# Transformer trunk with four gated mixers, output projection and MLP

A Trainium2 kernel in Tile, and a series of changes to it. Each change is traced through the code, then its result is given.

The kernel normalises the input, runs pooling, spatial and recurrent mixers, gates their four branches, projects the sum and applies an MLP with a final norm, mostly on blocks of 128 channels by 512 tokens. The operands of the large products are split into a `float32r` high part and a remainder; TensorE multiplies the parts into PSUM banks of the tags `mm` and `sm`, four slots each, which `bank` hands out in turn. ScalarE and VectorE evacuate and combine the blocks, the sync queue moves weights and spilled blocks, and gates, branch outputs and residuals wait in DRAM tiles. SBUF pools open and close in stages from the left and the right, with scratch blocks in the `st` tag of seven, later six, slots. Semaphores come from the recorded reads and writes of each tile, and a tile takes its slot at its first write.

## The inputs

The reference program's inputs, by name, type and shape:

~~~text
x: float32 [1, 1024, 1024]
c: float32 [1, 1024]
positions: int32 [1, 1024]
norm1_g: float32 [1, 1024]
norm2_g: float32 [1, 1024]
ada_w: float32 [1, 1024, 6144]
ada_b: float32 [1, 6144]
w_in: float32 [1, 1024, 9736]
dn_conv_w: float32 [1, 4, 1536]
dn_a_log: float32 [1, 4]
dn_dt_bias: float32 [1, 4]
dn_norm_g: float32 [1, 128]
pool_w: float32 [1, 4, 128, 128]
pool_scale: float32 [1, 512]
sg_ln_g: float32 [1, 512]
sg_ln_b: float32 [1, 512]
sg_w: float32 [1, 4, 128, 128]
sg_b: float32 [1, 4, 128]
ret_gn_g: float32 [1, 512]
w_br_dn: float32 [1, 512, 1024]
w_br_pool: float32 [1, 512, 1024]
w_br_sg: float32 [1, 512, 1024]
w_br_ret: float32 [1, 512, 1024]
w_out: float32 [1, 1024, 1024]
mlp_w1: float32 [1, 1024, 4096]
mlp_w2: float32 [1, 4096, 1024]
final_g: float32 [1024]
~~~

## The kernel

This version passes the check below. Parts that the changes do not touch are left out, as marked.

~~~python
import math
from contextlib import ExitStack
import numpy as np
import concourse.bass as bass
import concourse.tile as tile
from concourse import bass_utils, mybir
FP32 = mybir.dt.float32
FR = mybir.dt.float32r
I32 = mybir.dt.int32
AF = mybir.ActivationFunctionType
ALU = mybir.AluOpType
P = 128
D = 1024
T = 1024
NB = 8
NH = 4
EPS = 1e-6
WINDOWS = (2, 4, 8, 16)
DQ, DK, DV, DZ, PL, SU, SV, RQ, RK, RV, RG, GT = 0, 4, 8, 12, 16, 20, 24, 28, 32, 36, 40, 44
C_TRI, C_GT, C_ID, C_SUM, C_DEC, C_XI, C_ZETA, C_INV, C_SGN, C_CNT, C_T0, C_EPS, NCST = (
    0, 128, 256, 384, 400, 912, 1424, 1428, 1429, 1430, 1494, 1750, 1754)
R_N1, R_N2, R_FG, R_AB, R_CONV, R_DNG, R_PS, R_LG, R_LB, R_RGN, R_C, NPRM = (
# ... lines 23 to 52 left out
def layout(x, c, positions, norm1_g, norm2_g, ada_w, ada_b, w_in, dn_conv_w, dn_a_log,
           dn_dt_bias, dn_norm_g, pool_w, pool_scale, sg_ln_g, sg_ln_b, sg_w, sg_b, ret_gn_g,
           w_br_dn, w_br_pool, w_br_sg, w_br_ret, w_out, mlp_w1, mlp_w2, final_g):
    A = {k: np.asarray(v) for k, v in locals().items()}
# ... lines 57 to 87 left out
class Trunk:
    def __init__(self, ctx, tc, A, out, dbg=None, stop=None):
        self.ctx, self.tc, self.nc, self.A, self.out = ctx, tc, tc.nc, A, out
        self.dbg = dbg or {}
        self.stop = stop
        self.pre, self.plw = [], []
        self.lg = constants()[1]
    def split(self, raw, hi, lo, eng=None):
        nc = self.nc
        nc.scalar.copy(out=hi, in_=raw)
        (eng or nc.vector).tensor_tensor(out=lo, in0=raw, in1=hi.bitcast(FP32), op=ALU.subtract)
    def wload(self, src, eng=None):
        raw = self.wp.tile([P, 1024], FP32, tag="raw", name="raw", bufs=2)
        self.nc.sync.dma_start(out=raw, in_=src)
        hi = self.wp.tile([P, 1024], FR, tag="whi", name="whi", bufs=2)
        lo = self.wp.tile([P, 1024], FR, tag="wlo", name="wlo", bufs=2)
        self.split(raw, hi, lo, eng)
        return hi, lo
    def mm3(self, ps, wh, wl, rh, rl):
        n = len(wh)
        i = 0
        for k in range(n):
            for a, b in ((wh[k], rh[k]), (wh[k], rl[k]), (wl[k], rh[k])):
                self.nc.tensor.matmul(out=ps, lhsT=a, rhs=b, start=(i == 0), stop=(i == 3 * n - 1))
                i += 1
    def psm(self):
        return self.pp.tile([P, 512], FP32, tag="mm", name="mm", bufs=4)
    def pss(self):
        return self.pp.tile([P, 512], FP32, tag="sm", name="sm", bufs=4)
    def inproj(self, t, evac, w=None, halves=(0, 1), psum=None):
        wh, wl = w or self.wload(self.A["wt"][t])
        blk = lambda w: [w[:, k * P:(k + 1) * P] for k in range(NB)]
        for hf in halves:
            ps = (psum or self.psm)()
            self.mm3(ps, blk(wh), blk(wl), [self.hh[hf][:, k] for k in range(NB)],
                     [self.hl[hf][:, k] for k in range(NB)])
            evac(hf, ps)
    def cond_rows(self, pool):
        nc = self.nc
        row = self.wp.tile([P, D], FP32, tag="raw", name="crow", bufs=2)
        nc.sync.dma_start(out=row[0:1], in_=self.A["crow"])
        cond = pool.tile([P, D + 64], FP32, name="cond")
        for i in range(2):
            ps = self.pss()
            nc.tensor.matmul(out=ps, lhsT=self.one[0:1], rhs=row[0:1, i * 512:(i + 1) * 512], start=True, stop=True)
            nc.scalar.activation(out=cond[:, i * 512:(i + 1) * 512], in_=ps, func=AF.Silu)
        return cond
    def ada_dot(self, j, w, cond, junk, init, out):
        return self.nc.vector.tensor_tensor_reduce(out=junk, in0=w, in1=cond, scale=1.0, scalar=init, op0=ALU.mult,
                                            op1=ALU.add, accum_out=out)
# ... lines 138 to 147 left out
    def norm_block(self, x, rs, a, b, hi, lo, pool, tag, bufs):
        nc = self.nc
        t = pool.tile([P, 512], FP32, tag=tag, name="nt", bufs=bufs)
        nc.vector.scalar_tensor_tensor(out=t, in0=x, scalar=a, in1=rs, op0=ALU.mult, op1=ALU.mult)
        nc.scalar.activation(out=hi, in_=t, func=AF.Identity, bias=b)
        nc.vector.scalar_tensor_tensor(out=lo, in0=t, scalar=b, in1=hi.bitcast(FP32), op0=ALU.add, op1=ALU.subtract)
    def rms(self, ss, out, fast=False):
        nc = self.nc
        if fast:
            nc.scalar.activation(out=out, in_=ss, func=AF.Ln, bias=self.eps, scale=1.0 / D)
            self.tc.keep_in_program_order(nc.scalar.activation(out=out, in_=out, func=AF.Exp, scale=-0.5))
            return
        nc.scalar.activation(out=out, in_=ss, func=AF.Sqrt, bias=self.eps, scale=1.0 / D)
        for i in range(0, out.shape[1], P):
            nc.vector.reciprocal(out=out[:, i:i + P], in_=out[:, i:i + P])
    def start(self):
        nc, A = self.nc, self.A
        cp = self.cp
        self.cst = self.cq.tile([P, NCST], FP32, name="cst")
        self.prm = cp.tile([P, NPRM], FP32, name="prm")
        self.rowb = self.cq.tile([P, 520], FP32, name="rowb")
        self.one = cp.tile([P, P], FP32, name="one")
        self.eps = cp.tile([P, 1], FP32, name="eps")
        nc.gpsimd.memset(self.one, 1.0)
        nc.gpsimd.memset(self.eps, EPS)
        nc.sync.dma_start(out=self.prm, in_=A["prm"])
        cs = self.cst
        self.tri = cs[:, C_TRI:C_TRI + P]
        self.ident = cs[:, C_ID:C_ID + P]
        self.gtr = cp.tile([P, P], FR, name="gtr")
        self.oner = cp.tile([P, 1], FR, name="oner")
        self.modc = cp.tile([P, 48], FP32, name="modc")
        self.a1 = cp.tile([P, 8], FP32, name="a1")
        self.hh = [self.bp.tile([P, NB, 512], FR, tag="h", name="hh", bufs=4) for _ in range(2)]
        self.hl = [self.bp.tile([P, NB, 512], FR, tag="h", name="hl", bufs=4) for _ in range(2)]
        with self.tc.tile_pool(name="st", bufs=1, reuse_waits="tile") as st:
            self.tc.keep_in_program_order(nc.scalar.preload_act_table_set("silu_and_others"))
            cond = self.cond_rows(st)
            self.tc.keep_in_program_order(nc.scalar.preload_act_table_set("natural_log_exp_and_others"))
            xt, rs = {}, {}
            def load_x(hf, ks=range(NB)):
                for k in ks:
                    xt[hf, k] = st.tile([P, 512], FP32, tag="xt", name="xt", bufs=9)
                    nc.sync.dma_start(out=xt[hf, k], in_=A["xT"][k, :, hf * 512:(hf + 1) * 512])
            def stats(hf):
                ps = self.pss()
                ss = st.tile([P, 512], FP32, tag="ss", name="ss", bufs=1)
                for k in range(NB):
                    sq = ss if k == 0 else st.tile([P, 512], FP32, tag="sq", name="sq", bufs=2)
                    nc.scalar.activation(out=sq, in_=xt[hf, k], func=AF.Square)
                    if k:
                        nc.vector.tensor_tensor(out=ss, in0=ss, in1=sq, op=ALU.add)
                rs[hf] = st.tile([P, 512], FP32, tag="rs", name="rs", bufs=1)
# ... lines 201 to 203 left out
            def make_h(hf, k):
                x, a, b = xt[hf, k], self.a1[:, k:k + 1], self.modc[:, k:k + 1]
                hi, lo = self.hh[hf][:, k], self.hl[hf][:, k]
                (nc.vector if hf and k % 2 else nc.gpsimd).tensor_tensor(out=x, in0=x, in1=rs[hf], op=ALU.mult)
                t = st.tile([P, 512], FP32, tag="hf", name="hf", bufs=2)
                nc.scalar.activation(out=hi, in_=x, func=AF.Identity, scale=a, bias=b)
                if hf:
                    nc.vector.tensor_scalar(out=t, in0=x, scalar1=a, scalar2=b, op0=ALU.mult, op1=ALU.add)
                    nc.sync.dma_start(out=self.hd[k], in_=t)
                else:
                    nc.scalar.activation(out=t, in_=x, func=AF.Identity, scale=a, bias=b)
                nc.vector.tensor_tensor(out=lo, in0=t, in1=hi.bitcast(FP32), op=ALU.subtract)
            def load_w(t, eng):
                raw = self.wp.tile([P, 1024], FP32, tag="raw", name="raw", bufs=2)
                nc.sync.dma_start(out=raw, in_=A["wt"][t])
                if t % 2 == 0:
                    self.pair = [self.s4.tile([P, 2048], FR, tag=n, name=n, bufs=2) for n in ("plh", "pll")]
# ... lines 221 to 226 left out
            def coef(k):
                for j in (8 + k, k):
                    w = st.tile([P, D], FP32, tag="adaw", name="adaw", bufs=4)
# ... lines 230 to 248 left out
            ps = self.ps4 = [self.s4.tile([P, T], FP32, tag="p", name="p", bufs=4) for _ in range(4)]
            self.us = {(g, 0): self.s4.tile([P, 512], FP32, tag="u", name="u", bufs=4) for g in range(4)}
            def half(hf):
                for g in range(4):
                    self.inproj(PL + g, lambda hf, q, p=ps[g]: nc.scalar.copy(out=p[:, hf * 512:(hf + 1) * 512], in_=q),
                                self.plw[g], (hf,))
            later = []
            for g in range(2):
                self.su(g, (0,), sw[g], self.pss, later)
            half(0)
            stats(1)
# ... lines 260 to 265 left out
            self.wba = cp.tile([P, 8, 8], FP32, name="wba")
            self.tk = cp.tile([P, 8, 8], FP32, name="tk")
            nc.sync.dma_start(out=self.wba, in_=A["wba"].rearrange("p (k c) -> p k c", k=8))
            nc.vector.tensor_copy(out=self.gtr, in_=cs[:, C_GT:C_GT + P])
            nc.vector.tensor_copy(out=self.oner, in_=self.one[:, 0:1])
            for k in range(NB):
                make_h(1, k)
            half(1)
    def su(self, g, halves, w=None, psum=None, later=None):
        def evac(hf, ps):
            gelu = lambda: self.nc.scalar.activation(out=self.us[g, hf], in_=ps, func=AF.Gelu)
            gelu() if later is None else later.append(gelu)
        self.inproj(SU + g, evac, w, halves, psum)
    def spatial(self, sp):
        nc, A = self.nc, self.A
        if True:
            v = sp.tile([P, NB, 512], FP32, name="sv")
            wm = sp.tile([P, 4, P], FP32, name="sgw")
            nc.sync.dma_start(out=wm, in_=A["sgw"].rearrange("p (g t) -> p g t", g=4))
            nc.vector.tensor_tensor(out=wm, in0=wm, in1=self.tri.unsqueeze(1).broadcast_to([P, 4, P]), op=ALU.mult)
            prs = self.pss()
            nc.tensor.matmul(out=prs, lhsT=self.one, rhs=wm.rearrange("p g t -> p (g t)"), start=True, stop=True)
            bg = sp.tile([P, 4, P], FP32, name="bg")
# ... lines 289 to 292 left out
            for ch in range(2):
                n = 264 - 8 * ch
                wh, wl = [self.s4.tile([P, 8 * n], FR, tag=t, name="sv", bufs=2).rearrange("p (k c) -> p k c", k=NB)
# ... lines 296 to 300 left out
                for j in range(2):
                    raw = self.wp.tile([P, 1024], FP32, tag="raw", name="raw", bufs=2)
# ... lines 303 to 314 left out
            mv = sp.tile([P, NB, 2], FP32, name="mv")
            for tt in range(NB):
                stt = sp.tile([P, 6], FP32, tag="bst", name="bst", bufs=2)
                nc.vector.bn_stats(out=stt, in_=v[:, tt])
                nc.vector.bn_aggr(out=mv[:, tt], in_=stt)
            rstd = sp.tile([P, NB], FP32, name="rstd")
# ... lines 321 to 325 left out
            for hf in range(2):
                for g in range(4):
                    if hf:
                        self.us[g, 1] = self.s4.tile([P, 512], FP32, tag="u", name="u", bufs=4)
# ... lines 330 to 335 left out
                    m = sp.tile([P, 512], FP32, tag="m", name="m", bufs=2)
# ... lines 337 to 342 left out
    def pooling(self, sp):
        nc, A = self.nc, self.A
        if True:
            pw = sp.tile([P, 4, P], FP32, name="pw")
            nc.sync.dma_start(out=pw, in_=A["pw"].rearrange("p (g t) -> p g t", g=4))
            for g, win in enumerate(WINDOWS):
                p = self.ps4[g]
                s, w = p, 1
                while w < win:
                    s2 = sp.tile([P, T], FP32, tag="s", name="s", bufs=2)
# ... lines 353 to 355 left out
                e = sp.tile([P, 16], FP32, tag="e", name="e", bufs=2)
# ... lines 357 to 368 left out
    def proj(self, t, evac):
# ... lines 370 to 372 left out
        for hf in range(2):
# ... lines 374 to 384 left out
            yield
    def run(self, gen, hooks=None, steps=None, per=2):
        hooks = hooks or {}
        for n, _ in enumerate(gen):
            if n in hooks:
                hooks[n]()
            if steps is not None and n % per == per - 1:
                next(steps, None)
    def fill(self, n):
        while n and self.fillers:
            try:
                next(self.fillers[0])
                n -= 1
            except StopIteration:
                self.fillers.pop(0)
    def drain(self):
        self.fill(1 << 30)
# ... lines 402 to 409 left out
    def dn_prepare(self):
        nc, mp = self.nc, self.mp
        self.XX = mp.tile([P, NB, 64], FP32, name="XX")
        self.Yf, self.B1, self.TT = [mp.tile([P, NB, P], FP32, tag=n, name=n) for n in ("Yf", "B1", "TT")]
        for t in (self.XX, self.Yf, self.B1, self.TT):
            nc.gpsimd.memset(t, 0.0)
        self.Yf, self.B1 = [t[:, 0:4].rearrange("p a (b i) -> p (a b) i", b=2) for t in (self.Yf, self.B1)]
    def dn_scalars(self):
        nc, mp = self.nc, self.mp
        bl = self.tk.rearrange("p c m -> p m c")
        self.beta = mp.tile([P, 4, 8], FP32, name="beta")
        nc.scalar.activation(out=self.beta, in_=bl[:, 0:4], func=AF.Sigmoid)
        al = mp.tile([P, 4], FP32, name="al")
        nc.scalar.activation(out=al, in_=self.rowb[:, 512:516], func=AF.Exp)
        xx = mp.tile([P, 4, 8], FP32, name="xx")
        nc.vector.tensor_tensor(out=xx, in0=bl[:, 4:8], in1=self.rowb[:, 516:520].unsqueeze(2).broadcast_to([P, 4, 8]),
                                op=ALU.add)
        ab = mp.tile([P, 4, 8], FP32, name="ab")
# ... lines 428 to 431 left out
        a = mp.tile([P, 4, 8], FP32, name="a")
# ... lines 433 to 436 left out
        self.eg, self.ekl, self.egl = [mp.tile([P, 4, 8], FP32, name=n) for n in ("eg", "ekl", "egl")]
# ... lines 438 to 442 left out
        self.ngn = mp.tile([P, 4, 8], FP32, name="ngn")
        nc.vector.tensor_scalar_mul(out=self.ngn, in0=self.eg, scalar1=-1.0)
        self.ah = mp.tile([P, 4, 8], FR, name="ah")
        self.al = mp.tile([P, 4, 8], FR, name="alo")
        self.split(a, self.ah, self.al)
    def dn_proj(self, s, h):
# ... lines 449 to 451 left out
        def evac(hf, ps):
            if hf == 0:
                cv.append(mp.tile([P, T], FP32, tag="r4", name="raw4", bufs=3))
                cv.append(mp.tile([P, T], FP32, tag=("qT", "kT", "vT")[s], name="cv", bufs=(2, 2, 1)[s]))
            sl = slice(hf * 512, (hf + 1) * 512)
            nc.scalar.copy(out=cv[0][:, sl], in_=ps)
            nc.scalar.activation(out=cv[1][:, sl], in_=ps, func=AF.Copy, scale=w(3))
        def taps():
            for j in (2, 1, 0):
                d = 3 - j
                nc.vector.scalar_tensor_tensor(out=cv[1][:, d:], in0=cv[0][:, :T - d], scalar=w(j), in1=cv[1][:, d:],
                                               op0=ALU.mult, op1=ALU.add)
        def silu():
            i = nc.scalar.activation(out=cv[1], in_=cv[1], func=AF.Silu)
            if s == 0:
                self.tc.keep_in_program_order(i)
        return self.proj((DQ, DK, DV)[s] + h, evac), taps, silu, cv
    def gate_in(self, t):
        nc, mp = self.nc, self.mp
        z = mp.tile([P, T], FP32, tag="zT", name="zT", bufs=1)
        return z, self.proj(t, lambda hf, ps: nc.scalar.activation(out=z[:, hf * 512:(hf + 1) * 512], in_=ps,
                                                                   func=AF.Silu))
    def b4(self, ap):
        return ap.unsqueeze(2).broadcast_to([P, 4, P])
    def dn_decay(self, h):
# ... lines 477 to 480 left out
        for hf in range(2):
            c4 = slice(4 * hf, 4 * hf + 4)
            ath = mp.tile([P, 4, P], FR, tag="w5", name="ath", bufs=4)
            atl = mp.tile([P, 4, P], FR, tag="w5", name="atl", bufs=4)
# ... lines 485 to 490 left out
        for pe in pes:
            E = mp.tile([P, 4, P], FP32, tag="w5", name="E", bufs=4)
# ... lines 493 to 496 left out
    def dn_mix(self, h, q, kT, vT, Es):
        nc, mp = self.nc, self.mp
        sm = lambda n: mp.tile([P, 8], FP32, tag=n, name=n, bufs=2)
        kk, qq, bb, bk, nn, tmp = sm("kk"), sm("qq"), sm("bb"), sm("bk"), sm("nn"), sm("nt")
        kt = mp.tile([P, NB, P], FP32, tag="kt", name="kt", bufs=2)
        nv = mp.tile([P, NB, P], FP32, tag="vt", name="nv", bufs=2)
        N3 = mp.tile([P, NB, P], FP32, tag="N3", name="N3", bufs=2)
        Ab = mp.tile([P, NB, P], FP32, tag="Ab", name="Ab", bufs=2)
# ... lines 505 to 509 left out
        for c in range(NB):
            junk = mp.tile([P, P], FP32, tag="junk", name="junk", bufs=1)
# ... lines 512 to 514 left out
        q2 = mp.tile([P, T], FP32, tag="r4", name="q2", bufs=3)
# ... lines 516 to 547 left out
        for hf in range(2):
            sl = slice(hf * 512, (hf + 1) * 512)
            qs = [mp.tile([P, 512], FR, tag="w5", name=n, bufs=4) for n in ("qh", "ql")]
# ... lines 551 to 555 left out
        qd = self.dp.tile([1, T], FP32, tag="qd", name="qd", bufs=2)
        nc.sync.dma_start(out=qd, in_=q2[0:1])
        nc.sync.dma_start(out=qq, in_=qd.rearrange("o (c p) -> (o p) c", p=P))
        nr = mp.tile([P, 32, 32], FP32, tag="nr", name="nr")
        nd = self.dp.tile([4, 8, 32, 32], FP32, tag="nd", name="nd", bufs=2)
# ... lines 561 to 565 left out
    def dn_inverse(self, s):
        nc, mp = self.nc, self.mp
        N3, nr = s["N3"], s["nr"]
        tt = mp.tile([P, 32, 8], FP32, tag="tt", name="tt")
# ... lines 570 to 572 left out
        for j in range(31):
            m = 31 - j
            tmp = mp.tile([P, 31, 8], FP32, tag="ttm", name="ttm", bufs=1)
# ... lines 576 to 579 left out
        t2 = mp.tile([P, 8, 32], FP32, tag="t2", name="t2")
        nc.vector.tensor_copy(out=t2, in_=tt.rearrange("p i q -> p q i"))
        td = self.dp.tile([4, 8, 32, 32], FP32, tag="td", name="td", bufs=2)
        te = self.dp.tile([4, 8, 32, 32], FP32, tag="te", name="te", bufs=2)
# ... lines 584 to 593 left out
    def dn_levels(self, s):
        nc, mp = self.nc, self.mp
        N3, TT, XX, Yf = s["N3"], self.TT, self.XX, self.Yf
        def mm(n, lhsT, rhs, rows=P):
            ps = self.pss()
            for c in range(NB):
                nc.tensor.matmul(out=ps[:rows, c * n:(c + 1) * n], lhsT=lhsT(c), rhs=rhs(c), start=True, stop=True)
            return ps[:, :8 * n].rearrange("p (c i) -> p c i", c=8)
# ... lines 602 to 610 left out
        Y2 = mp.tile([P, NB, 64], FP32, tag="w5", name="Y2", bufs=4)
# ... lines 612 to 614 left out
    def dn_scan(self, h, s):
        nc, mp = self.nc, self.mp
        qT, kT, kt, nv, Ab, qq, TT = s["q"], s["k"], s["kt"], s["nv"], s["Ab"], s["qq"], self.TT
        sm = lambda n: mp.tile([P, 8], FP32, tag=n, name=n, bufs=2)
        o = mp.tile([P, NB, P], FP32, tag="o", name="o")
        S = None
        sd = lambda n: mp.tile([P, P], FP32, tag=n, name=n, bufs=2)
        ms = sm("ms")
        for c in range(NB):
# ... lines 624 to 654 left out
            junk = mp.tile([P, P], FP32, tag="junk", name="junk", bufs=1)
            nc.scalar.activation(out=junk, in_=o[:, c], func=AF.Square, accum_out=ms[:, c:c + 1])
            if c < NB - 1:
                S = Sn
# ... lines 659 to 676 left out
    def rope_tables(self):
        nc, mp = self.nc, self.mp
        cs = self.cst
        pi = mp.tile([P, T], I32, tag="r4", name="posi", bufs=3)
        nc.sync.dma_start(out=pi, in_=self.A["pos"][0].partition_broadcast(P))
        ang = mp.tile([P, T], FP32, tag="r4", name="ang", bufs=3)
        nc.vector.tensor_copy(out=ang, in_=pi)
        nc.vector.tensor_scalar_mul(out=ang, in0=ang, scalar1=cs[:, C_INV:C_INV + 1])
        n = mp.tile([P, T], FP32, tag="r4", name="nrot", bufs=3)
# ... lines 686 to 695 left out
        self.sinT = mp.tile([P, T], FP32, tag="Yf", name="sinT")
        self.cosT = mp.tile([P, T], FP32, tag="B1", name="cosT")
# ... lines 698 to 701 left out
    def ret_proj(self, s, h):
        nc, mp = self.nc, self.mp
        raw = []
        def evac(hf, ps):
            if hf == 0:
                raw.append(mp.tile([P, T], FP32, tag=("qT", "kT", "vT")[s], name="rraw", bufs=(2, 2, 1)[s]))
            nc.scalar.copy(out=raw[0][:, hf * 512:(hf + 1) * 512], in_=ps)
        def rope():
            sw = mp.tile([P, T], FP32, tag="r4", name="sw", bufs=3)
            nc.gpsimd.dma_start(out=sw[0:64], in_=raw[0][64:128])
            nc.gpsimd.dma_start(out=sw[64:128], in_=raw[0][0:64])
            nc.vector.tensor_tensor(out=raw[0], in0=raw[0], in1=self.cosT, op=ALU.mult)
            nc.vector.tensor_tensor(out=sw, in0=sw, in1=self.sinT, op=ALU.mult)
            nc.vector.tensor_tensor(out=raw[0], in0=raw[0], in1=sw, op=ALU.add)
        return self.proj((RQ, RK, RV)[s] + h, evac), rope, raw
    def ret_mix(self, h, qT, kT, vT):
        nc, mp = self.nc, self.mp
        gc = float(np.exp(self.lg[h] * P))
        kt = mp.tile([P, NB, P], FP32, tag="kt", name="rkt", bufs=2)
        vt = mp.tile([P, NB, P], FP32, tag="vt", name="rvt", bufs=2)
        sc = mp.tile([P, NB, P], FP32, tag="Ab", name="sc", bufs=2)
        Sall = mp.tile([P, NB, P], FP32, tag="TT", name="Sall")
        o = mp.tile([P, NB, P], FP32, tag="nr", name="ro")
        cb = lambda t, c: t[:, c * P:(c + 1) * P]
        mv = mp.tile([P, NB, 2], FP32, tag="rmv", name="rmv", bufs=2)
# ... lines 727 to 731 left out
        qx = mp.tile([P, NB, P], FP32, tag="N3", name="qx", bufs=2)
# ... lines 733 to 736 left out
        for hf in range(2):
# ... lines 738 to 767 left out
            for j in range(4):
                bst = mp.tile([P, 6], FP32, tag="rbst", name="rbst", bufs=2)
# ... lines 770 to 772 left out
        rs, x, tmp = [mp.tile([P, 8], FP32, tag=n, name=n, bufs=2) for n in ("fq", "fx", "nt")]
# ... lines 774 to 780 left out
    def mixers(self):
# ... lines 782 to 800 left out
        E = self.dn_decay(0)
# ... lines 802 to 805 left out
        for h in range(4):
# ... lines 807 to 810 left out
            if h < 3:
# ... lines 812 to 821 left out
                E = self.dn_decay(h + 1)
# ... lines 823 to 862 left out
    def opset(self, pool, tag, bufs=4):
        t = pool.tile([P, 2, 4, 512], FR, tag=tag, name="op", bufs=bufs)
        return [(t[:, 0, k], t[:, 1, k]) for k in range(4)]
    def put(self, s, k, x):
        hi, lo = s[k]
        self.nc.scalar.copy(out=hi, in_=x)
        self.nc.vector.tensor_tensor(out=lo, in0=x, in1=hi.bitcast(FP32), op=ALU.subtract)
    def halves(self, tag, raw, bufs):
        n = raw.shape[1]
        hi = self.pb.tile([P, n, 512], FR, tag=tag + "h", name=tag + "h", bufs=bufs)
        lo = self.pb.tile([P, n, 512], FR, tag=tag + "l", name=tag + "l", bufs=bufs)
        self.split(raw, hi, lo)
        return [(hi[:, i], lo[:, i]) for i in range(n)]
    def product(self, ps, w, op, start):
        wh, wl = w
        n = 0
        for k in range(4):
            sl = slice(k * P, (k + 1) * P)
            rh, rl = self.S[op][k]
            for a, b in ((wh[:, sl], rh), (wh[:, sl], rl), (wl[:, sl], rh)):
                self.nc.tensor.matmul(out=ps, lhsT=a, rhs=b, start=start and n == 0, stop=(n == 11),
                                      skip_group_check=True)
                n += 1
    def bank(self):
        self.nbank = getattr(self, "nbank", 0) + 1
        return self.psm() if self.nbank % 2 else self.pss()
    def st(self, name):
        return self.pb.tile([P, 512], FP32, tag="st", name=name, bufs=self.nst)
    def gprep(self, t, W):
        nc = self.nc
        add = lambda o, a, b: nc.vector.tensor_tensor(out=o, in0=a, in1=b, op=ALU.add)
        r1 = self.wp.tile([P, 1024], FP32, tag="raw", name="raw", bufs=2)
        nc.sync.dma_start(out=r1, in_=self.A["wt"][t])
        r2 = self.pb.tile([P, 2, 512], FP32, tag="raw2", name="raw2", bufs=2)
        nc.sync.dma_start(out=r2, in_=self.A["wt"][t + 1].rearrange("p (b n) -> p b n", b=2))
        yield
        hi = self.wp.tile([P, 1024], FR, tag="whi", name="whi", bufs=2)
        lo = self.wp.tile([P, 1024], FR, tag="wlo", name="wlo", bufs=2)
        self.split(r1, hi, lo)
        W["a11"], W["a12"] = (hi[:, :512], lo[:, :512]), (hi[:, 512:], lo[:, 512:])
        W["a22"], = self.halves("d", r2[:, 1:2], 2)
        yield
        add(r2[:, 1], r2[:, 0], r2[:, 1])
        add(r2[:, 0], r2[:, 0], r1[:, :512])
        add(r1[:, :512], r2[:, 1], r1[:, :512])
        add(r1[:, 512:], r1[:, :512], r1[:, 512:])
        yield
        W["s3"], W["s1"] = self.halves("g", r2, 1)
        yield
        W["s2"], W["s4"] = self.halves("c", r1.rearrange("p (b n) -> p b n", b=2), 1)
        yield
    def gates(self, order):
# ... lines 915 to 918 left out
        self.sgd = {(br, dm, hf): self.dp.tile([P, 512], FP32, name=f"sg{br}_{dm}_{hf}") for br in order
                    for dm in range(NB) for hf in range(2)}
        pairs = [(br, m) for br in order for m in range(4)]
        tile_of = lambda br, m: GT + br * 8 + 2 * m
        def gate(x, ps, br, dm, hf):
            nc.scalar.activation(out=x, in_=ps, func=AF.Sigmoid)
            nc.sync.dma_start(out=self.sgd[br, dm, hf], in_=x)
        cond = self.cond_rows(self.pb)
        for j in range(2):
            self.inproj(tile_of(*pairs[0]) + j, lambda hf, ps: gate(self.st("g"), ps, order[0], j, hf))
        hh, hl = self.hh, self.hl
        q = lambda hf, o: [(hh[hf][:, o + k], hl[hf][:, o + k]) for k in range(4)]
        self.S = {"b11": q(0, 0), "b21": q(0, 4), "b22": q(1, 4), "n1": q(1, 0)}
        for o in ("n2", "t3", "t4"):
            self.S[o] = self.opset(self.xb, "b16")
        W = {}
        for _ in self.gprep(tile_of(*pairs[1]), W):
            pass
        for k in range(4):
            x11, x21, x12, x22 = [self.st("hr") for _ in range(4)]
            nc.sync.dma_start(out=x12, in_=self.hd[k])
            nc.sync.dma_start(out=x22, in_=self.hd[k + 4])
            tt(nc.vector, x11, hh[0][:, k].bitcast(FP32), hl[0][:, k].bitcast(FP32), ALU.add)
            tt(nc.vector, x21, hh[0][:, k + 4].bitcast(FP32), hl[0][:, k + 4].bitcast(FP32), ALU.add)
            tt(nc.vector, x11, x11, x12, ALU.subtract)
            self.put(self.S["n1"], k, x11)
            tt(nc.vector, x12, x22, x12, ALU.subtract)
            self.put(self.S["t3"], k, x12)
            neg(x22, x22, x11)
            self.put(self.S["n2"], k, x22)
            neg(x21, x22, x21)
            self.put(self.S["t4"], k, x21)
        def unit(br, m, W, nxt, after):
            d0, d1 = 2 * m, 2 * m + 1
            step = lambda: nxt and next(nxt, None)
            def prod(ps, w, o, start):
                self.product(ps, W[w], o, start)
                after(o)
            a, b, c = self.bank(), self.bank(), self.bank()
            step()
            prod(a, "a11", "b11", True)
            x11 = self.st("x11")
            nc.scalar.copy(out=x11, in_=a)
            prod(b, "a12", "b21", True)
            tt(nc.vector, x11, b, x11, ALU.add)
            gate(x11, x11, br, d0, 0)
            step()
            prod(a, "s2", "n2", False)
            x21 = self.st("x21")
            nc.scalar.copy(out=x21, in_=a)
            prod(c, "s3", "t3", True)
            x22 = self.st("x22")
            nc.scalar.copy(out=x22, in_=c)
            step()
            prod(a, "s1", "n1", False)
            neg(x22, a, x22)
            gate(x22, x22, br, d1, 1)
            step()
            prod(c, "a22", "t4", False)
            neg(x21, c, x21)
            gate(x21, x21, br, d1, 0)
            prod(a, "s4", "b22", False)
            step()
            gate(self.st("x12"), a, br, d0, 1)
        self.y = {}
        first = order[0]
        for n in range(1, len(pairs)):
            N = {}
            last = n == len(pairs) - 1
            nxt = None if last else self.gprep(tile_of(*pairs[n + 1]), N)
            def after(o):
                if o == "n2":
                    self.ypair(first, self.xb, "b16", 1)
                    self.load_y(first)
# ... lines 993 to 997 left out
            W = N
    def ypair(self, br, pool, tag, i):
        self.y.setdefault(br, [None, None])[i] = pool.tile([P, 4, T], FR, tag=tag, name="y", bufs=4)
    def load_y(self, br, ks=range(4)):
        yh, yl = self.y[br]
        for k in ks:
            for hf in range(2):
                sl = slice(hf * 512, (hf + 1) * 512)
                raw = self.st("yraw")
                self.nc.sync.dma_start(out=raw, in_=self.yd[br][k][:, sl])
                self.split(raw, yh[:, k, sl], yl[:, k, sl])
    def branches(self, order):
        nc, A = self.nc, self.A
        self.acc = [self.xb.tile([P, NB, 512], FP32, tag="b16", name="acc", bufs=4) for _ in range(2)]
# ... lines 1012 to 1014 left out
        def fetch(u):
            i, br, dm, hf = u
            sig[u] = self.st("sig")
            nc.sync.dma_start(out=sig[u], in_=self.sgd[br, dm, hf])
        def weights(i, br, m):
            raw = self.wp.tile([P, 1024], FP32, tag="raw", name="raw", bufs=2)
            nc.sync.dma_start(out=raw, in_=A["wbr"][br, m])
            w[br, m] = self.halves("gc"[(4 * i + m) % 2], raw.rearrange("p (b n) -> p b n", b=2), 1)
# ... lines 1023 to 1052 left out
        for hf in range(2):
            self.mh[hf] = self.bp.tile([P, NB, 512], FR, tag="h", name="mh", bufs=4)
            self.ml[hf] = self.bp.tile([P, NB, 512], FR, tag="h", name="ml", bufs=4)
            for d in range(NB):
                self.split(self.acc[hf][:, d], self.mh[hf][:, d], self.ml[hf][:, d])
    def outproj(self):
        nc, A, bp = self.nc, self.A, self.pb
        blk = lambda w: [w[:, k * P:(k + 1) * P] for k in range(NB)]
        self.a2 = self.cp.tile([P, 8], FP32, name="a2")
# ... lines 1062 to 1064 left out
        self.x1d = [[self.dp.tile([P, 512], FP32, name=f"x1d{h}_{d}") for d in range(NB)] for h in range(2)]
        for hf in range(2):
            x1 = self.x1[hf] = self.xb.tile([P, NB, 512], FP32, tag="b16", name="x1", bufs=4)
            ssq = self.st("ssq")
            for db in range(NB):
                wh, wl = self.wload(A["wo"][db])
                xr = self.st("xr")
                nc.sync.dma_start(out=xr, in_=A["xT"][db, :, hf * 512:(hf + 1) * 512])
                ps = self.psm()
                self.mm3(ps, blk(wh), blk(wl), [self.mh[hf][:, k] for k in range(NB)],
                         [self.ml[hf][:, k] for k in range(NB)])
                nc.vector.scalar_tensor_tensor(out=x1[:, db], in0=ps, scalar=self.modc[:, 16 + db:17 + db], in1=xr,
                                               op0=ALU.mult, op1=ALU.add)
                nc.sync.dma_start(out=self.x1d[hf][db], in_=x1[:, db])
                self.sumsq(x1[:, db], ssq, db, nc.vector if db == NB - 1 else nc.gpsimd)
                if hf == 1:
                    self.h2_first(db, rs)
            if hf == 0:
                ps = self.pss()
                nc.tensor.matmul(out=ps, lhsT=self.one, rhs=ssq, start=True, stop=True)
                rs = self.st("rs")
                self.rms(ps, rs)
                self.S = {"b11": self.opset(self.xb, "b16"), "b21": self.opset(self.xb, "b16")}
        self.ssq2 = ssq
    def h2_raw(self, hf, k, rs, eng):
        x = self.x1[hf][:, k]
        eng.tensor_tensor(out=x, in0=x, in1=rs, op=ALU.mult)
        self.nc.scalar.activation(out=x, in_=x, func=AF.Identity, scale=self.a2[:, k:k + 1],
                                  bias=self.modc[:, 24 + k:25 + k])
    def h2_first(self, k, rs):
        self.h2_raw(0, k, rs, self.nc.vector)
        self.put(self.S["b11" if k < 4 else "b21"], k % 4, self.x1[0][:, k])
    def h2_n2(self, k, rs):
        nc = self.nc
        self.h2_raw(1, k, rs, nc.vector)
        self.h2_raw(1, k + 4, rs, nc.vector)
        x11, x21, x12, x22 = self.x1[0][:, k], self.x1[0][:, k + 4], self.x1[1][:, k], self.x1[1][:, k + 4]
        neg = lambda o, a, b: nc.vector.scalar_tensor_tensor(out=o, in0=a, scalar=-1.0, in1=b, op0=ALU.mult,
                                                             op1=ALU.subtract)
        n2 = self.st("n2")
        nc.vector.tensor_tensor(out=x11, in0=x11, in1=x12, op=ALU.subtract)
        neg(n2, x22, x11)
        self.put(self.S["n2"], k, n2)
        neg(x21, n2, x21)
    def h2_t3(self, k):
        x12, x22 = self.x1[1][:, k], self.x1[1][:, k + 4]
        self.nc.vector.tensor_tensor(out=x12, in0=x22, in1=x12, op=ALU.subtract)
        self.put(self.S["t3"], k, x12)
    def wraw(self, src, rows=slice(0, 4)):
        raw = self.pb.tile([P, 4, 512], FP32, tag="raw", name="raw", bufs=2)
        self.nc.sync.dma_start(out=raw[:, rows], in_=src.rearrange("p (b n) -> p b n", b=4)[:, rows])
        return raw
    def wprep(self, src, W, early=False):
        nc = self.nc
        add = lambda o, a, b: nc.vector.tensor_tensor(out=o, in0=a, in1=b, op=ALU.add)
# ... lines 1120 to 1133 left out
    def mlp(self):
        nc, A, pm = self.nc, self.A, self.pb
        NP, NE = 16, 8
# ... lines 1137 to 1139 left out
        def asq(o, x):
            nc.scalar.activation(out=o, in_=x, func=AF.Relu)
            nc.scalar.activation(out=o, in_=o, func=AF.Square)
        OPS = ("b11", "b21", "n2", "t3", "n1", "t4", "b22")
        ad = {(o, p): self.dp.tile([P, 512], FP32, name=f"ad_{o}_{p}") for o in OPS for p in range(NP)}
# ... lines 1145 to 1150 left out
        early = pm.tile([P, 8, 512], FP32, tag="ex", name="early", bufs=1)
        banks = []
        def first(p):
            banks.append(self.bank())
            self.product(banks[p], w[p][0], "b11", True)
            nc.scalar.copy(out=early[:, p], in_=banks[p])
        def second(p):
            self.product(banks[p], w[p][1], "b21", False)
            x = self.st("x11")
            asq(x, banks[p])
            store("b11", p, x)
        for p in range(NE):
            if p + 2 < NE:
                w.append(self.halves("agc"[(p + 2) % 3], self.wraw(A["w1"][p + 2], slice(2, 4))[:, 2:4], 1))
            first(p)
            if p == 0:
                ps = self.bank()
                nc.tensor.matmul(out=ps, lhsT=self.one, rhs=self.ssq2, start=True, stop=True)
                rs = self.st("rs")
                self.rms(ps, rs)
            else:
                second(p - 1)
                if p < 5:
                    self.h2_n2(p - 1, rs)
                elif p == 5:
                    for k in range(4):
                        self.h2_t3(k)
                elif p == 6:
                    for k in range(4):
                        self.put(self.S["n1"], k, self.x1[0][:, k])
        second(NE - 1)
        W = {}
        for _ in self.wprep(A["w1"][0], W, True):
            pass
        for k in range(4):
            self.put(self.S["t4"], k, self.x1[0][:, k + 4])
        self.S["b22"] = self.opset(self.xb, "b16")
        for k in range(4):
            self.put(self.S["b22"], k, self.x1[1][:, k + 4])
        sums = self.xb.tile([P, 8, 512], FP32, tag="b16", name="sums", bufs=4)
        ns = [0]
        def fresh():
            ns[0] += 1
            return sums[:, ns[0] % 8]
# ... lines 1195 to 1198 left out
            def prod(ps, w, o, start):
                self.product(ps, W[w], o, start)
                after(o)
# ... lines 1202 to 1257 left out
        def load(c, o):
            if c == 0:
                pool, tag = home.get(hole[0], (self.bp, "h"))
                self.S2[o] = self.opset(pool, tag, 1 if tag == "ex" else 4)
            for j in range(4):
                r = self.st("ar")
                nc.sync.dma_start(out=r, in_=ad[o, 4 * c + j])
                self.put(self.S2[o], j, r)
        for p in range(NP):
# ... lines 1267 to 1270 left out
            N = {}
            nxt = self.wprep(A["w1"][p + 1], N, p + 1 < NE) if not last else self.wprep(A["w2"][0], N)
            after = lambda o: None
            if last:
                def after(o):
                    hole[0] = o
                    if o != "b22":
                        load(0, order[order.index(o) + 1])
            up(p, W, nxt, after)
            W = N
        self.S = self.S2
        x1 = [self.xb.tile([P, NB, 512], FP32, tag="b16", name="x1", bufs=4) for _ in range(2)]
        ng = self.ng2 = self.cp.tile([P, 8], FP32, name="ng2")
        nc.vector.tensor_scalar_mul(out=ng, in0=self.modc[:, 40:48], scalar1=-1.0)
        ssq, pq, nsq = [None, None], [None, None], [0, 0]
        def square(d, hf):
            x, n = x1[hf][:, d], nsq[hf]
            nsq[hf] += 1
            if n == 0:
                ssq[hf] = self.st("ssq")
                nc.scalar.activation(out=ssq[hf], in_=x, func=AF.Square)
                return
            s = self.st("sq")
            nc.scalar.activation(out=s, in_=x, func=AF.Square)
            if n < 6:
                tt(nc.vector, ssq[hf], ssq[hf], s, ALU.add)
                return
            if n == 6:
                pq[hf] = self.bank()
                nc.tensor.matmul(out=pq[hf], lhsT=self.one, rhs=ssq[hf], start=True, stop=False)
            nc.tensor.matmul(out=pq[hf], lhsT=self.one, rhs=s, start=False, stop=(n == 7))
        def down(c, m, W, nxt, after):
            d0, d1 = 2 * m, 2 * m + 1
            g0, n1 = self.modc[:, 40 + d0:41 + d0], ng[:, d1:d1 + 1]
            x11, x12, x21, x22 = x1[0][:, d0], x1[1][:, d0], x1[0][:, d1], x1[1][:, d1]
            a, c_, b = self.bank(), self.bank(), self.bank()
            step = lambda: nxt and next(nxt)
            def prod(ps, w, o, start):
                self.product(ps, W[w], o, start)
                after(o)
            def snap(ps, x, g):
                if c == 0:
                    nc.scalar.activation(out=x, in_=ps, func=AF.Copy, scale=g)
                    return
                v = self.st("v")
                nc.scalar.activation(out=v, in_=ps, func=AF.Copy, scale=g)
                tt(nc.vector, x, x, v, ALU.add)
            def add(ps, x, g):
                stt(x, ps, g, x, ALU.mult, ALU.add)
# ... lines 1320 to 1357 left out
            if c == 1:
                for d, hf in ((d0, 0), (d1, 0), (d0, 1), (d1, 1)):
                    r = self.st("x1r")
                    nc.sync.dma_start(out=r, in_=self.x1d[hf][d])
                    tt(nc.vector, x1[hf][:, d], x1[hf][:, d], r, ALU.add)
            if c == 3:
                for d, hf in ((d0, 1),) if end else ((d0, 0), (d1, 0), (d0, 1), (d1, 1)):
                    square(d, hf)
        for c in range(4):
            for m in range(4):
                turn = m == 3 and c < 3
                N = {}
                nxt = None if (c, m) == (3, 3) else self.wprep(A["w2"][4 * c + m + 1], N)
                after = lambda o: None
                if turn:
                    after = lambda o: load(c + 1, o)
                down(c, m, W, nxt, after)
                W = N
        for hf in range(2):
            rs = self.st("rs")
            self.rms(pq[hf], rs)
            for db in range(NB):
                x = x1[hf][:, db]
                stt(x, x, self.prm[:, R_FG + db:R_FG + db + 1], rs, ALU.mult, ALU.mult)
                if db % 2:
                    nc.sync.dma_start(out=self.out[db - 1:db + 1, :, hf * 512:(hf + 1) * 512].rearrange("d p t -> p d t"),
                                      in_=x1[hf][:, db - 1:db + 1])
    def sumsq(self, x, ssq, i, eng):
        nc = self.nc
        if i == 0:
            nc.scalar.activation(out=ssq, in_=x, func=AF.Square)
        else:
            sq = self.st("sq")
            nc.scalar.activation(out=sq, in_=x, func=AF.Square)
            eng.tensor_tensor(out=ssq, in0=ssq, in1=sq, op=ALU.add)
    def pad(self, stack, side, n):
        pool = stack.enter_context(self.tc.tile_pool(name=f"pad{n}{side}", bufs=1, side=side))
        t = pool.tile([P, n // 4], FP32, name="pad")
        self.nc.gpsimd.memset(t, 0.0)
    def build(self):
        ctx, tc = self.ctx, self.tc
        self.cp = ctx.enter_context(tc.tile_pool(name="cp", bufs=1))
        self.pad(ctx, "left", 128)
        self.bp = ctx.enter_context(tc.tile_pool(name="bp", bufs=1))
        self.pp = ctx.enter_context(tc.tile_pool(name="pp", bufs=1, space=bass.MemoryType.PSUM))
        dp = self.dp = ctx.enter_context(tc.tile_pool(name="dp", bufs=1, space=bass.MemoryType.DRAM))
        self.nst = 7
        self.hd = [dp.tile([P, 512], FP32, name=f"hd{k}") for k in range(NB)]
        self.yd = [[dp.tile([P, T], FP32, name=f"yd{b}_{h}") for h in range(4)] for b in range(4)]
        right = ExitStack()
        self.pad(ctx, "right", 32)
        self.wp = right.enter_context(tc.tile_pool(name="wp", bufs=1, side="right"))
        with tc.tile_pool(name="cq", bufs=1, side="right") as self.cq:
            s4 = ExitStack()
            self.s4 = s4.enter_context(tc.tile_pool(name="s4", bufs=1, reuse_waits="tile"))
            self.start()
            with tc.tile_pool(name="sp", bufs=1, reuse_waits="tile") as sp:
                self.pooling(sp)
                self.spatial(sp)
            s4.close()
            with tc.tile_pool(name="mp", bufs=1, reuse_waits="tile") as mp:
                self.mp = mp
                self.mixers()
        self.xb = ctx.enter_context(tc.tile_pool(name="xb", bufs=1, reuse_waits="tile"))
        self.pb = right.enter_context(tc.tile_pool(name="pb", bufs=1, side="right", reuse_waits="tile"))
        self.gates((1, 2, 0, 3))
        self.branches((1, 2, 0, 3))
        self.outproj()
        right.close()
        with tc.tile_pool(name="pm", bufs=1, side="right", reuse_waits="tile") as self.pb:
            self.nst = 6
            self.mlp()
def kernel(**inputs):
# ... lines 1431 to 1434 left out
    A = {k[3:]: nc.dram_tensor(k, v.shape, mybir.dt.from_np(v.dtype), kind="ExternalInput").ap()
         for k, v in arrays.items()}
    out = nc.dram_tensor("out_0_dram", (NB, P, T), FP32, kind="ExternalOutput").ap()
# ... lines 1438 to 1444 left out
~~~

## The check

Each version is built for the chip and then run in the instruction-level simulator with its race detector on. The run must end, and the outputs must be finite and agree with the reference within bounds. A version can fail by a data race (a PSUM bank conflict among them), a semaphore race, a deadlock, NaN or inf, wrong values, a read of memory that it has not written, or a refusal by the build. The simulator fills memory that was never written with NaN and refuses most reads of bytes that still belong to an earlier tile. Tile gives a tile its slot at its first write; tiles of one tag take their slots in the order in which the code first writes them, while other ready work may be reordered; a deadlock over slots is found when the kernel is built.

## Change 1, to the kernel above

~~~diff
--- before.py
+++ after.py
@@ -924,8 +924,10 @@
             nc.scalar.activation(out=x, in_=ps, func=AF.Sigmoid)
             nc.sync.dma_start(out=self.sgd[br, dm, hf], in_=x)
         cond = self.cond_rows(self.pb)
-        for j in range(2):
-            self.inproj(tile_of(*pairs[0]) + j, lambda hf, ps: gate(self.st("g"), ps, order[0], j, hf))
+        for tag, n, bufs, dt in (("raw2", 1024, 2, FP32), ("gh", 1024, 1, FR), ("gl", 1024, 1, FR), ("ch", 1024, 1, FR),
+                                 ("cl", 1024, 1, FR), ("dh", 512, 2, FR), ("dl", 512, 2, FR)):
+            self.pb.tile([P, n], dt, tag=tag, name=tag, bufs=bufs)
+        w0 = [self.wload(A["wt"][tile_of(*pairs[0]) + j]) for j in range(2)]
         hh, hl = self.hh, self.hl
         q = lambda hf, o: [(hh[hf][:, o + k], hl[hf][:, o + k]) for k in range(4)]
         self.S = {"b11": q(0, 0), "b21": q(0, 4), "b22": q(1, 4), "n1": q(1, 0)}
~~~

In `gates`, the `inproj` loop over the first pair's two weight tiles is replaced by unwritten `self.pb` tiles for seven tags and two `wload` calls kept in `w0`. Two things are to be checked: whether every `self.sgd` tile that `fetch` loads in `branches` has been written, and whether the tiles that `gprep` later writes under those seven tags fit and get their slots.

`order` is `(1, 2, 0, 3)`, so `pairs[0]` is `(1, 0)`. The removed loop called `gate` with `order[0], j, hf` for two `j` and two halves, which filled `self.sgd[1, 0, 0]`, `[1, 0, 1]`, `[1, 1, 0]` and `[1, 1, 1]`. `unit` also calls `gate`, for `d0` and `d1` of its pair, but its loop is `for n in range(1, len(pairs))` and starts at `(1, 1)`, whose blocks are 2 and 3. `w0` holds two split weight tiles that no matmul reads. Four DRAM tiles therefore have no writer.

The seven `self.pb` tiles are never written, so they take no slot. Their sizes are those of `gprep`: 4096 bytes for `raw2`, `gh`, `gl`, `ch` and `cl`, 2048 for `dh` and `dl`, with the same `bufs`. This place holds.

In `branches`, `acc` covers all `NB` blocks of both halves, and `fetch` loads each gate by `nc.sync.dma_start(out=sig[u], in_=self.sgd[br, dm, hf])`. For branch 1, block 0, half 0 the source is `sg1_0_0`, whose 128 × 512 elements are still the NaN of unwritten memory.

Verdict: it produces NaN or inf.

Result: the version produced NaN or inf.

~~~text
NonfiniteError: sg1_0_0_6137 has 65536 nan elements, 100%
~~~

## Change 2, to the kernel above

~~~diff
--- before.py
+++ after.py
@@ -168,6 +168,7 @@
         self.rowb = self.cq.tile([P, 520], FP32, name="rowb")
         self.one = cp.tile([P, P], FP32, name="one")
         self.eps = cp.tile([P, 1], FP32, name="eps")
+        self.rt = cp.tile([P, 8], FP32, name="rt")
         nc.gpsimd.memset(self.one, 1.0)
         nc.gpsimd.memset(self.eps, EPS)
         nc.sync.dma_start(out=self.prm, in_=A["prm"])
@@ -177,6 +178,7 @@
         self.gtr = cp.tile([P, P], FR, name="gtr")
         self.oner = cp.tile([P, 1], FR, name="oner")
         self.modc = cp.tile([P, 48], FP32, name="modc")
+        self.idk = cp.tile([P, P], FP32, name="idk")
         self.a1 = cp.tile([P, 8], FP32, name="a1")
         self.hh = [self.bp.tile([P, NB, 512], FR, tag="h", name="hh", bufs=4) for _ in range(2)]
         self.hl = [self.bp.tile([P, NB, 512], FR, tag="h", name="hl", bufs=4) for _ in range(2)]
@@ -267,6 +269,7 @@
             self.tk = cp.tile([P, 8, 8], FP32, name="tk")
             nc.sync.dma_start(out=self.wba, in_=A["wba"].rearrange("p (k c) -> p k c", k=8))
             nc.vector.tensor_copy(out=self.gtr, in_=cs[:, C_GT:C_GT + P])
+            nc.gpsimd.tensor_copy(out=self.idk, in_=cs[:, C_ID:C_ID + P])
             nc.vector.tensor_copy(out=self.oner, in_=self.one[:, 0:1])
             for k in range(NB):
                 make_h(1, k)
@@ -924,16 +927,16 @@
             nc.scalar.activation(out=x, in_=ps, func=AF.Sigmoid)
             nc.sync.dma_start(out=self.sgd[br, dm, hf], in_=x)
         cond = self.cond_rows(self.pb)
-        for j in range(2):
-            self.inproj(tile_of(*pairs[0]) + j, lambda hf, ps: gate(self.st("g"), ps, order[0], j, hf))
+        for tag, n, bufs, dt in (("raw2", 1024, 2, FP32), ("gh", 1024, 1, FR), ("gl", 1024, 1, FR), ("ch", 1024, 1, FR),
+                                 ("cl", 1024, 1, FR), ("dh", 512, 2, FR), ("dl", 512, 2, FR)):
+            self.pb.tile([P, n], dt, tag=tag, name=tag, bufs=bufs)
+        w0 = [self.wload(A["wt"][tile_of(*pairs[0]) + j]) for j in range(2)]
         hh, hl = self.hh, self.hl
         q = lambda hf, o: [(hh[hf][:, o + k], hl[hf][:, o + k]) for k in range(4)]
         self.S = {"b11": q(0, 0), "b21": q(0, 4), "b22": q(1, 4), "n1": q(1, 0)}
         for o in ("n2", "t3", "t4"):
             self.S[o] = self.opset(self.xb, "b16")
-        W = {}
-        for _ in self.gprep(tile_of(*pairs[1]), W):
-            pass
+        n1 = []
         for k in range(4):
             x11, x21, x12, x22 = [self.st("hr") for _ in range(4)]
             nc.sync.dma_start(out=x12, in_=self.hd[k])
@@ -941,13 +944,20 @@
             tt(nc.vector, x11, hh[0][:, k].bitcast(FP32), hl[0][:, k].bitcast(FP32), ALU.add)
             tt(nc.vector, x21, hh[0][:, k + 4].bitcast(FP32), hl[0][:, k + 4].bitcast(FP32), ALU.add)
             tt(nc.vector, x11, x11, x12, ALU.subtract)
-            self.put(self.S["n1"], k, x11)
+            n1.append(x11)
             tt(nc.vector, x12, x22, x12, ALU.subtract)
             self.put(self.S["t3"], k, x12)
             neg(x22, x22, x11)
             self.put(self.S["n2"], k, x22)
             neg(x21, x22, x21)
             self.put(self.S["t4"], k, x21)
+        for j in range(2):
+            self.inproj(tile_of(*pairs[0]) + j, lambda hf, ps: gate(self.st("g"), ps, order[0], j, hf), w0[j])
+        for k in range(4):
+            self.put(self.S["n1"], k, n1[k])
+        W = {}
+        for _ in self.gprep(tile_of(*pairs[1]), W):
+            pass
         def unit(br, m, W, nxt, after):
             d0, d1 = 2 * m, 2 * m + 1
             step = lambda: nxt and next(nxt, None)
@@ -1080,10 +1090,9 @@
                 if hf == 1:
                     self.h2_first(db, rs)
             if hf == 0:
-                ps = self.pss()
-                nc.tensor.matmul(out=ps, lhsT=self.one, rhs=ssq, start=True, stop=True)
-                rs = self.st("rs")
-                self.rms(ps, rs)
+                ps, rs = self.pss(), self.pss()
+                self.sums_of(ps, ssq, True, True)
+                self.spread(rs, self.root(ps, 0))
                 self.S = {"b11": self.opset(self.xb, "b16"), "b21": self.opset(self.xb, "b16")}
         self.ssq2 = ssq
     def h2_raw(self, hf, k, rs, eng):
@@ -1390,6 +1399,19 @@
             sq = self.st("sq")
             nc.scalar.activation(out=sq, in_=x, func=AF.Square)
             eng.tensor_tensor(out=ssq, in0=ssq, in1=sq, op=ALU.add)
+    def sums_of(self, ps, sq, start, stop):
+        for b in range(4):
+            self.nc.tensor.matmul(out=ps[:, b:b + 1], lhsT=sq[:, b * P:(b + 1) * P], rhs=self.one[:, 0:1], start=start,
+                                  stop=stop, skip_group_check=True)
+    def root(self, ps, hf):
+        r = self.rt[:, 4 * hf:4 * hf + 4]
+        self.nc.scalar.activation(out=r, in_=ps[:, 0:4], func=AF.Sqrt, bias=self.eps, scale=1.0 / D)
+        self.nc.vector.reciprocal(out=r, in_=r)
+        return r
+    def spread(self, ps, r):
+        for b in range(4):
+            self.nc.tensor.matmul(out=ps[:, b * P:(b + 1) * P], lhsT=r[:, b:b + 1].broadcast_to([P, P]), rhs=self.idk,
+                                  start=True, stop=True)
     def pad(self, stack, side, n):
         pool = stack.enter_context(self.tc.tile_pool(name=f"pad{n}{side}", bufs=1, side=side))
         t = pool.tile([P, n // 4], FP32, name="pad")
~~~

The change moves the first pair's `inproj` calls and the `n1` puts later in `gates`, and in `outproj` builds `rs` in PSUM through `sums_of`, `root` and `spread`. Two things are to be checked: whether the seven `st` slots suffice while the four `x11` tiles in `n1` wait, and whether the four column matmuls of `sums_of`, each with `start=True` in one bank, leave every column's sum intact.

Each `k` of the operand loop takes four `hr` tiles from `st`, and `self.nst` is 7. `x12` ends with the `t3` put, `x22` with `neg(x21, x22, x21)`, and `x21` with the `t4` put, all inside the same `k`. Only `x11` waits in `n1`. At `k` = 3 three older `x11` and four new tiles make seven. After the loop four are held, and the four `g` tiles of the moved `inproj` pass through the other three slots, each freed by its own DMA to `self.sgd`. None of these releases needs an `n1` put, so the slots suffice. The puts stand after `inproj` in the code, so its recorded reads of `hh[1]` and `hl[1]` hold them back.

In `sums_of` column `b` is one matmul with `start` and `stop` both true. The Trainium skill's PSUM page states that a first matmul clears the written-bits of the bank but leaves the data. The next column's start therefore keeps the earlier sums, and no later matmul adds to them. `root` reads all four columns afterwards. `spread` multiplies by `self.idk`, copied in `start`, into a second bank, which `h2_first` reads as its only PSUM operand.

Verdict: it passes the check.

Result: the version passed the check.

## Change 3, to the kernel above

~~~diff
--- before.py
+++ after.py
@@ -168,6 +168,7 @@
         self.rowb = self.cq.tile([P, 520], FP32, name="rowb")
         self.one = cp.tile([P, P], FP32, name="one")
         self.eps = cp.tile([P, 1], FP32, name="eps")
+        self.rt = cp.tile([P, 8], FP32, name="rt")
         nc.gpsimd.memset(self.one, 1.0)
         nc.gpsimd.memset(self.eps, EPS)
         nc.sync.dma_start(out=self.prm, in_=A["prm"])
@@ -177,6 +178,7 @@
         self.gtr = cp.tile([P, P], FR, name="gtr")
         self.oner = cp.tile([P, 1], FR, name="oner")
         self.modc = cp.tile([P, 48], FP32, name="modc")
+        self.idk = cp.tile([P, P], FP32, name="idk")
         self.a1 = cp.tile([P, 8], FP32, name="a1")
         self.hh = [self.bp.tile([P, NB, 512], FR, tag="h", name="hh", bufs=4) for _ in range(2)]
         self.hl = [self.bp.tile([P, NB, 512], FR, tag="h", name="hl", bufs=4) for _ in range(2)]
@@ -267,6 +269,7 @@
             self.tk = cp.tile([P, 8, 8], FP32, name="tk")
             nc.sync.dma_start(out=self.wba, in_=A["wba"].rearrange("p (k c) -> p k c", k=8))
             nc.vector.tensor_copy(out=self.gtr, in_=cs[:, C_GT:C_GT + P])
+            nc.gpsimd.tensor_copy(out=self.idk, in_=cs[:, C_ID:C_ID + P])
             nc.vector.tensor_copy(out=self.oner, in_=self.one[:, 0:1])
             for k in range(NB):
                 make_h(1, k)
@@ -924,16 +927,16 @@
             nc.scalar.activation(out=x, in_=ps, func=AF.Sigmoid)
             nc.sync.dma_start(out=self.sgd[br, dm, hf], in_=x)
         cond = self.cond_rows(self.pb)
-        for j in range(2):
-            self.inproj(tile_of(*pairs[0]) + j, lambda hf, ps: gate(self.st("g"), ps, order[0], j, hf))
+        for tag, n, bufs, dt in (("raw2", 1024, 2, FP32), ("gh", 1024, 1, FR), ("gl", 1024, 1, FR), ("ch", 1024, 1, FR),
+                                 ("cl", 1024, 1, FR), ("dh", 512, 2, FR), ("dl", 512, 2, FR)):
+            self.pb.tile([P, n], dt, tag=tag, name=tag, bufs=bufs)
+        w0 = [self.wload(A["wt"][tile_of(*pairs[0]) + j]) for j in range(2)]
         hh, hl = self.hh, self.hl
         q = lambda hf, o: [(hh[hf][:, o + k], hl[hf][:, o + k]) for k in range(4)]
         self.S = {"b11": q(0, 0), "b21": q(0, 4), "b22": q(1, 4), "n1": q(1, 0)}
         for o in ("n2", "t3", "t4"):
             self.S[o] = self.opset(self.xb, "b16")
-        W = {}
-        for _ in self.gprep(tile_of(*pairs[1]), W):
-            pass
+        n1 = []
         for k in range(4):
             x11, x21, x12, x22 = [self.st("hr") for _ in range(4)]
             nc.sync.dma_start(out=x12, in_=self.hd[k])
@@ -941,13 +944,20 @@
             tt(nc.vector, x11, hh[0][:, k].bitcast(FP32), hl[0][:, k].bitcast(FP32), ALU.add)
             tt(nc.vector, x21, hh[0][:, k + 4].bitcast(FP32), hl[0][:, k + 4].bitcast(FP32), ALU.add)
             tt(nc.vector, x11, x11, x12, ALU.subtract)
-            self.put(self.S["n1"], k, x11)
+            n1.append(x11)
             tt(nc.vector, x12, x22, x12, ALU.subtract)
             self.put(self.S["t3"], k, x12)
             neg(x22, x22, x11)
             self.put(self.S["n2"], k, x22)
             neg(x21, x22, x21)
             self.put(self.S["t4"], k, x21)
+        for j in range(2):
+            self.inproj(tile_of(*pairs[0]) + j, lambda hf, ps: gate(self.st("g"), ps, order[0], j, hf), w0[j])
+        for k in range(4):
+            self.put(self.S["n1"], k, n1[k])
+        W = {}
+        for _ in self.gprep(tile_of(*pairs[1]), W):
+            pass
         def unit(br, m, W, nxt, after):
             d0, d1 = 2 * m, 2 * m + 1
             step = lambda: nxt and next(nxt, None)
~~~

The change adds `self.rt` and `self.idk` to `cp`, and in `gates` loads the first pair's weights early but runs its `inproj`, the `n1` puts and the first `gprep` after the operand loop. Two things are to be checked: whether `inproj` reads `hh[1]` and `hl[1]` before the `n1` puts overwrite them, and whether the seven `st` slots cover the four held `x11` tiles plus the others.

`self.S["n1"]` is `q(1, 0)`, the blocks 0 to 3 of `hh[1]` and `hl[1]`. Inside the operand loop the puts go to `t3`, `n2` and `t4`, which are fresh `b16` tiles of `self.xb`, and the adds read only `hh[0]` and `hl[0]`; `n1.append(x11)` writes nothing. The two `inproj` calls come next and read all eight blocks of both halves. The `n1` puts stand after them in the code, so the recorded reads make the puts' `scalar.copy` and subtract wait. `inproj` sees the unmodified operands. Both of its weight pairs, in two `whi` and two `wlo` slots, are read before `gprep` writes a third.

`self.nst` is 7. Within one `k`, `x12`, `x22` and `x21` all meet their last reader, and `x11` alone stays. At `k` = 3 that is three held and four new, seven in all. Afterwards four are held, and the four `g` tiles share three slots, each released by its DMA to `self.sgd`, which needs no put. The puts then free the `x11` tiles. `self.rt` is never written or read, and so takes no slot.

Verdict: it passes the check.

Result: the version passed the check.
